# A change to a kernel

A Trainium2 kernel in raw Bass. Each change is traced through the code before it is run; then its result is given, and at the end why.

## The inputs

From the reference program:

~~~python
D_MODEL = 1024
BATCH = 1
SEQ = 512
DEPTH = 2
CONF_WIDTH = 512
CONF_KERNEL = 31
SC_WIDTH = 512
SC_KERNEL = 3
MLA_HEADS = 8
QK_NOPE = 64
QK_ROPE = 32
V_HEAD = 64
Q_LORA = 384
KV_LORA = 256
MLA_WIDTH = MLA_HEADS * V_HEAD
ROPE_THETA = 10000.0
Q_BLOCK = 128
N_BRANCH = 3
LN_EPS = 1e-5
RMS_EPS = 1e-6
DEEPNORM_ALPHA = (2 * DEPTH) ** 0.25
DEEPNORM_BETA = (8 * DEPTH) ** -0.25
ADA_SCALE = 0.5
IN_SIZES = (2 * CONF_WIDTH, CONF_WIDTH, 3 * SC_WIDTH, SC_WIDTH, Q_LORA, KV_LORA, QK_ROPE, MLA_WIDTH, N_BRANCH * D_MODEL)
D_IN = 2 * CONF_WIDTH + CONF_WIDTH + 3 * SC_WIDTH + SC_WIDTH + Q_LORA + KV_LORA + QK_ROPE + MLA_WIDTH + N_BRANCH * D_MODEL
CTX_LEN = 256
GRID_W = 64
N_MIXERS = 2
EXPAND = 2
D_INNER = EXPAND * D_MODEL
MLSTM_HEADS = 4
MLSTM_HEAD_DIM = D_INNER // MLSTM_HEADS
CHUNK = 64
CONV_K = 3
FOURIER_GROUPS = 8
FOURIER_GROUP_DIM = D_INNER // FOURIER_GROUPS
N_MLSTM_LAYERS = (DEPTH + 1) // 2
N_FOURIER_LAYERS = DEPTH // 2
EPS = 1e-6
H = MLSTM_HEADS
def setup_inputs(seed=0):
    out = dict(first_inputs(seed))
    for name, value in second_inputs(seed + 1).items():
        if name != "x":
            out[name + "_2"] = value
    return out
def setup_inputs(seed=0):
    import zlib
    import numpy as np
    out = dict(_drawn_inputs(seed))
    spreads = {}
    factors = {'b_ada': 8.0,
     'conv_a_w': 2.808,
     'conv_a_b': 8.0,
     'ln_a_g': 8.0,
     'ln_a_b': 8.0,
     'q_norm_g': 8.0,
     'kv_norm_g': 8.0,
     'w_uq': 8.0,
     'w_ukv': 4.372,
     'w_c_out': 4.558,
     'm_conv_b_2': 3.446,
     'm_b_i_2': 8.0}
    for name, (base, spread) in spreads.items():
        noise = np.random.default_rng([zlib.crc32(name.encode()), seed]).standard_normal(out[name].shape)
        drawn = base * np.exp(spread * noise) if base else spread * noise
        out[name] = __import__('jax').numpy.asarray(drawn.astype(out[name].dtype))
    for name, factor in factors.items():
        out[name] = (out[name] * factor).astype(out[name].dtype)
    return out
~~~

## The kernel

This version passes the check below. Parts that the changes do not touch are left out, as marked.

~~~python
from contextlib import ExitStack
import numpy as np
import concourse.bass as bass
from concourse import mybir
F32 = mybir.dt.float32
F32R = mybir.dt.float32r
I32 = mybir.dt.int32
ACT = mybir.ActivationFunctionType
ALU = mybir.AluOpType
AX = mybir.AxisListType.X
D = 1024
KT = D // 128
S = 512
# ... lines 14 to 22 left out
SM_SCALE = (NOPE + ROPE) ** -0.5
CTX = 256
SEQ = CTX + S
# ... lines 26 to 28 left out
MH = 4
DH = E2 // MH
NC = DH // 128
# ... lines 32 to 36 left out
POOL_PIECE = 256
# ... lines 38 to 66 left out
class Count:
# ... lines 68 to 75 left out
    def also(self, *label):
        assert label not in self.at, label
        self.at[label] = self.n
    def when(self, *label):
        return self.known[label] if self.known is not None else 1
def program(nc, io, known):
    ctx = ExitStack()
    with ctx:
# ... lines 84 to 93 left out
        R_T, R_Q, R_V, R_C = 138 * KB, 148 * KB, 180 * KB, 196 * KB
        T = 2 * KB
# ... lines 96 to 135 left out
        ident, mask, ones = (at(R_C + T + 512 * i, [128, 128]) for i in range(3))
# ... lines 137 to 144 left out
        eps_ln, eps_rms = at(o_small, [128, 1]), at(o_small + 32, [128, 1])
        scale1 = at(o_small + 64, [128, 2, KT])
        mx, nb, ri = (at(o_small + 128 + 32 * i, [128, 2]) for i in range(3))
        rs, eps_x, spare = at(o_small + 224, [128, 4]), at(o_small + 256, [128, 1]), at(o_small + 288, [128, 1])
# ... lines 149 to 156 left out
        banks = [ctx.enter_context(nc.psum_tensor(f"bank{i}", [128, 512], F32)) for i in range(8)]
        x_park = nc.dram_tensor("x_park", [KT, 128, S], F32, kind="Internal").ap()
        pe_done, act_done, dve_done = sem("pe_done"), sem("act_done"), sem("dve_done")
# ... lines 160 to 162 left out
        shift_landed, scale_landed = ([[sem(f"{n}_landed{g}{half}") for half in range(2)] for g in range(4)] for n in ("shift", "scale"))
        own_landed, first_vec_landed = sem("own_landed"), sem("first_vec_landed")
        ada_sums, ada_taken = sem("ada_sums"), sem("ada_taken")
        c_landed, vec_landed, ident_landed, causal_landed, pos_landed = (sem(f"{n}_landed") for n in ("c", "vec", "ident", "causal", "pos"))
# ... lines 167 to 186 left out
        g_F = [at((100 + 3 * i) * KB, [128, SEQ]) for i in range(2)]
        g_M = [at((106 + 3 * i) * KB, [128, SEQ]) for i in range(2)]
# ... lines 189 to 193 left out
        y_b = at(132 * KB, [128, NC, S])
# ... lines 195 to 198 left out
        g_G = at(o_acc, [128, SEQ])
        s_f = at(o_acc, [128, SEQ])
        h_c = at(164 * KB, [128, 4, DH])
        yH, yL = at(172 * KB, [128, NC, S], F32R), at(180 * KB, [128, NC, S], F32R)
        t2 = [at((188 + 2 * i) * KB, [128, S]) for i in range(4)]
        mask_b = at(R_C, [128, 128])
        m_cols = at(R_C + 512, [128, 4, 4, 8])
# ... lines 206 to 226 left out
        xc_park = nc.dram_tensor("xc_park", [MH, NC, 128, S], F32, kind="Internal").ap()
# ... lines 228 to 231 left out
        xm_back, xc_back, s_back = sem("xm_back"), sem("xc_back"), sem("s_back")
# ... lines 233 to 250 left out
        AB = {key: BASE_A + i for i, key in enumerate(A_ORDER)}
# ... lines 252 to 267 left out
        def Z_BANK(h): return 1 if h else 0
# ... lines 269 to 272 left out
        cp, ca, cd = (Count(known and known[i]) for i in range(3))
        p, a, d = cp.mark, ca.mark, cd.mark
        P, A, Dn = cp.when, ca.when, cd.when
# ... lines 276 to 302 left out
        ADA_AT = [[46 + 32 * m // len(part) for m in range(len(part))] for part in ADA_PRODUCTS]
# ... lines 304 to 306 left out
        ADA_DONE = [[max(m for m, t in enumerate(tiles) if t == k) for k in range(len(order))] for tiles, order in zip(ADA_TILE, ADA_ORDER)]
# ... lines 308 to 311 left out
        def _(sp):
# ... lines 313 to 371 left out
            for n, source in enumerate(A_SOURCE):
# ... lines 373 to 379 left out
        def _(pool):
            def low_part(b, slot):
                pool.wait_ge(weights_hi, b + 1)
                for i in range(0, BLK, POOL_PIECE):
                    part = slice(i, i + POOL_PIECE)
                    low = pool.tensor_tensor(w_lo[slot][:, part], w_raw[slot][:, part], w_hi[slot][:, part].bitcast(F32), ALU.subtract)
                low.then_inc(weights_lo, 1)
            def key_value_low(b):
                pool.wait_ge(weights_hi, b + 1)
                for n in range(4):
                    t, i = n // 2, 4 * (n % 2)
                    part = slice(POOL_PIECE * n, POOL_PIECE * (n + 1))
                    low, high = (w[b % RING][:, part].rearrange("p (h c) -> p h c", h=4) for w in (w_lo, w_hi))
                    low = pool.tensor_tensor(low, by_head(w_raw[b % RING])[:, i:i + 4, t, :], high.bitcast(F32), ALU.subtract)
                low.then_inc(weights_lo, 1)
            def key_rope_low(b):
                pool.wait_ge(weights_hi, b + 1)
                high, raw = (w[:].rearrange("p (t c) -> p t c", c=128) for w in (hi_of(b), raw_of(b)))
                for t in (0, KT // 2):
                    tiles = slice(t, t + KT // 2)
                    low = pool.tensor_tensor(high[:, tiles, 0:64], raw[:, tiles, 64:128], high[:, tiles, 64:128].bitcast(F32), ALU.subtract)
                low.then_inc(weights_lo, 1)
            for b in range(B_UKV(0)):
# ... lines 403 to 406 left out
                for i in range(0, BLK, POOL_PIECE):
                    part = slice(i, i + POOL_PIECE)
                    low = pool.tensor_tensor(lo_of(b)[:, part], raw_of(b)[:, part], hi_of(b)[:, part].bitcast(F32), ALU.subtract)
# ... lines 410 to 428 left out
            for b in range(BASE_A, BASE_B):
                low_part(b, b % RING)
                for h in range(MH):
                    for c in range(NC):
                        if (h or c < 3) and b == ((AB["x", h, 3],) * 2 + (AB["q", h, 0], AB["q", h, 1]) if h else (AB["x", 1, 0], AB["gates", 1], AB["x", 1, 2], AB["q", 0, 1]))[c]:
                            pool.wait_ge(act_done, A("xcH", h, c))
                            for i in range(0, SEQ, POOL_PIECE):
                                part = slice(i, i + POOL_PIECE)
                                low = pool.tensor_tensor(xcL[:, c, part], c_acc[c % 2][:, part], xcH[:, c, part].bitcast(F32), ALU.subtract)
# ... lines 438 to 442 left out
        def _(act):
# ... lines 444 to 466 left out
            def first_u(j):
# ... lines 468 to 470 left out
                act.activation(uH[:, j, :], x[:, j, :], ACT.Identity, bias=ada[:, 0, j:j + 1], scale=scale1[:, 0, j:j + 1])\
                    .then_inc(act_done, a(0, "uH", j))
            act.dma_start(vec[:, 0:FIRST_VEC], io["vectors"][:, 0:FIRST_VEC]).then_inc(first_vec_landed, 16)
            act.dma_start(ident[:], io["ident"]).then_inc(ident_landed, 16)
# ... lines 475 to 477 left out
            act.activation(c_t[:], c_in[:], ACT.Tanh, scale=0.5).then_inc(act_done, a("c_tanh"))
# ... lines 479 to 484 left out
            def root_ahead():
                act.activation(spare[:], eps_rms[:], ACT.Sqrt).then_inc(act_done, a())
# ... lines 487 to 494 left out
            def norm_squares(tiles, js, cols, label, tmp=tmp, ready=None):
                for j in js:
# ... lines 497 to 501 left out
                    act.activation(tmp[j % n][:, 0:cols], tiles[:, j, :], ACT.Square).then_inc(act_done, a(*label, "sq", j))
# ... lines 503 to 508 left out
            def norm_std(cols, n, label, tmp=tmp, bank=3):
                act.wait_ge(pe_done, P(*label, "sq", n - 1))
                if cols == S:
                    cols = S // 4
                act.activation(tmp[2][:, 0:cols], banks[bank][:, 0:cols], ACT.Sqrt, bias=eps_rms[:], scale=1.0 / (128 * n))\
                    .then_inc(act_done, a(*label, "std"))
            def norm_high(hi, j, cols, shift, label, tmp=tmp):
                act.wait_ge(dve_done, Dn(*label, "scaled", j))
                act.activation(hi[:, j, :], tmp[3 + j % 2][:, 0:cols], ACT.Identity, bias=shift).then_inc(act_done, a(*label, "uH", j))
            def x_source(l, i): return io["x"][i] if l == 0 else x_park[i]
            for l in range(L1):
# ... lines 520 to 554 left out
                act.activation(tmp[2][:, 0:128], banks[2][:, 0:128], ACT.Sqrt, bias=eps_rms[:], scale=1.0 / QL).then_inc(act_done, a(l, "q_std"))
# ... lines 556 to 565 left out
                act.activation(tmp[0][:], banks[2][:], ACT.Sqrt, bias=eps_rms[:], scale=1.0 / KVL).then_inc(act_done, a(l, "kv_std"))
# ... lines 567 to 587 left out
                def exp_unit():
# ... lines 589 to 597 left out
                    act.activation(prob[:, u % 2, 0:n], banks[3 + u % 2][:, 0:n], ACT.Exp, bias=nb[:, u % 2:u % 2 + 1],
                                   scale=SM_SCALE, accum_out=rs[:, u % 4:u % 4 + 1]).then_inc(act_done, a(l, "exp", u))
                def scale_unit(u):
                    n = (UNITS[u][0] + 1) * 128
                    act.wait_ge(dve_done, Dn(l, "rsum", u))
                    act.activation(prob[:, u % 2, 0:n], prob[:, u % 2, 0:n], ACT.Copy, scale=ri[:, u % 2:u % 2 + 1]).then_inc(act_done, a(l, "scaled", u))
# ... lines 604 to 609 left out
                def first_tap(j):
                    act.wait_ge(dve_done, Dn(l, "a", j))
                    act.activation(a_acc[:, j, :], a_pad[:, j, 0:S], ACT.Identity, bias=V("conv_a_b", l, j), scale=V("conv_a_w", l, j * TAPS_A))\
# ... lines 613 to 634 left out
                for j in range(NA):
                    def mid(j=j):
# ... lines 637 to 639 left out
                        act.activation(tmp[j % 2][:], banks[0][:], ACT.Tanh, scale=0.5).then_inc(act_done, a(l, "a2", j))
# ... lines 641 to 647 left out
                for j in range(NA):
                    for k, name in enumerate(("xb", "gc", "gb", "bg")):
                        def mid(j=j, k=k, name=name):
# ... lines 651 to 655 left out
                            if name == "bg":
# ... lines 657 to 660 left out
                                act.activation(tmp[0][:], banks[k % 2][:], ACT.Tanh, scale=0.5).then_inc(act_done, a(l, "bg", j))
# ... lines 662 to 665 left out
                for j in range(NA):
                    def mid(j=j):
# ... lines 668 to 672 left out
                        act.activation(tmp[0][:], banks[j % 2][:], ACT.Tanh, scale=0.5).then_inc(act_done, a(l, "ag", j))
                        split_to(B_AG(l) + j + 1 + RING)
                    units(24 + j, mid)
                for j in range(NA):
                    def mid(j=j):
                        act.wait_ge(pe_done, P(l, "cg", j))
                        act.wait_ge(dve_done, Dn(l, "csilu", j - 1) if j else Dn(l, "ag", NA - 1))
                        act.activation(tmp[0][:], banks[j % 2][:], ACT.Tanh, scale=0.5).then_inc(act_done, a(l, "cg", j))
# ... lines 681 to 685 left out
                def c_high(j):
# ... lines 687 to 689 left out
                    act.activation(cH[:, j, :], c_silu[:, j, :], ACT.Copy, scale=0.5).then_inc(act_done, a(l, "cH", j))
                def merge_gate(j, k):
# ... lines 692 to 697 left out
                    act.activation(sig[3 * c + k][:], banks[(3 * c + k) % 2][:], ACT.Tanh, scale=0.5)\
# ... lines 699 to 706 left out
                act.activation(tmp[2][:, 0:128], banks[3][:, 0:128], ACT.Sqrt, bias=eps_ln[:], scale=1.0 / WA).then_inc(act_done, a(l, "a_std"))
# ... lines 708 to 711 left out
                for j in range(NA):
# ... lines 713 to 715 left out
                    act.activation(a_acc[:, j, :], a_acc[:, j, :], ACT.Identity, bias=V("ln_a_b", l, j), scale=V("ln_a_g", l, j))\
                        .then_inc(act_done, a(l, "a_affine", j))
                    act.wait_ge(act_done, A(l, "a_affine", j))
                    act.activation(tmp[j % 2][:], a_acc[:, j, :], ACT.Tanh, scale=0.5).then_inc(act_done, a(l, "a_tanh", j))
                merge_gate(0, 2)
                for j in range(NA):
                    act.wait_ge(dve_done, Dn(l, "a_out", j))
                    act.activation(aH[:, j, :], a_acc[:, j, :], ACT.Copy, scale=0.25).then_inc(act_done, a(l, "aH", j))
# ... lines 724 to 729 left out
                for q in range(4):
# ... lines 731 to 736 left out
                    for n in range(6):
                        act.wait_ge(pe_done, P(l, "yb", 2 * q + n // 3, n % 3))
                        split_to(B_Y(l) + 9 * q + 6 + (n + 1) // 2 + RING)
                        if n >= 4:
# ... lines 741 to 743 left out
                            act.activation(mH[:, j, :], sig[3 * c][:], ACT.Copy, scale=0.5).then_inc(act_done, a(l, "mH", j))
# ... lines 745 to 775 left out
                act.activation(tmp[2][:, 0:128], banks[3 + l][:, 0:128], ACT.Sqrt, bias=eps_x[:], scale=1.0 / D).then_inc(act_done, a(l, "x_std"))
# ... lines 777 to 810 left out
            def first_taps(c):
# ... lines 812 to 816 left out
                act.activation(acc[:, 0:CTX], line_pad[c % 2][:, 0:CTX], ACT.Identity, bias=V("m_conv_b", 0, c), scale=w(3)).then_inc(act_done, a())
                act.activation(acc[:, CTX:].rearrange("p (r w) -> p r w", w=GW), grid_pad[c % 2][:, 0:GR, 0:GW], ACT.Identity,
                               bias=V("m_conv_b", 0, c), scale=w(0)).then_inc(act_done, a("first_taps", c))
# ... lines 820 to 822 left out
            def xc_high(h, c):
                act.wait_ge(dve_done, Dn("xc", h, c))
                act.dma_start(xc_park[h, c], c_acc[c % 2][:, CTX:]).then_inc(xc_parked[c % 2], 16)
# ... lines 826 to 828 left out
            def last_input():
# ... lines 830 to 844 left out
                act.dma_start(xc_park[0, 3], c_acc[1][:, CTX:]).then_inc(xc_parked[1], 16)
# ... lines 846 to 854 left out
            act.activation(spare[:], eps_rms[:], ACT.Tanh).then_inc(act_done, a())
# ... lines 856 to 882 left out
            for h in range(MH):
# ... lines 884 to 918 left out
                for e in range(NC):
                    act.wait_ge(pe_done, P("k", h, e))
                    latents, context = KEY_BANK[e % 2]
                    act.activation(kH[:, e, CTX:], banks[latents][:], ACT.Copy, scale=DH ** -0.5).then_inc(act_done, a("kH", h, e))
                    act.activation(kH[:, e, 0:CTX], banks[context][:, 0:CTX], ACT.Copy, scale=DH ** -0.5).then_inc(act_done, a("kcH", h, e))
# ... lines 924 to 946 left out
                        xc_tanh(1, 2)
                        pads(1, 3)
                    xc_high(h + 1, 2)
                    score_out(h, 2)
                    score_out(h, 3)
                    continue
                for i in range(4):
                    if i == 3:
                        act.wait_ge(dve_done, Dn("g_G_row", 1))
                        act.activation(g_G[32:40, :], g_Mb[0:8, :], ACT.Copy).then_inc(act_done, a("g_G_low"))
                    score_out(h, i)
                    if i == 0:
                        act.wait_ge(dve_done, Dn("g_abs"))
# ... lines 960 to 981 stand in the diff
                    act.wait_ge(act_done, A("g_row", h, 1))
                    for k in range(2):
                        bias = m_cols[:, i, k, 4 * k + h:4 * k + h + 1]
                        act.activation(w_dir[:, k, d0:d1], w_dir[:, k, d0:d1], ACT.Exp, bias=bias).then_inc(act_done, a())
                        spans = [(0, d0)] if k == 0 else [(0, CTX), (d1, SEQ)]
                        for lo, hi in spans:
                            if lo < hi:
                                act.activation(w_dir[:, k, lo:hi], g_row[:, k, lo:hi], ACT.Exp, bias=bias).then_inc(act_done, a())
                    ca.also("w_dir", h, i)
                def values(tiles):
                    for t in tiles:
                        act.wait_ge(pe_done, P("v_t", h, t))
                        if h and t == 0:
                            act.wait_ge(pe_done, P("pv", h - 1, 3))
                        act.activation(vH[:, t, :], banks[V_BANK[t]][:], ACT.Copy).then_inc(act_done, a("vH", h, t))
                def o_tanh(i):
                    act.wait_ge(pe_done, P("o", h, i))
                    act.wait_ge(dve_done, Dn("ya", *divmod(NC * h + i - 1, NC)) if h or i else Dn("m_cols"))
                    act.activation(t2[0][:], banks[O_BANK(h)][:], ACT.Tanh, scale=0.5).then_inc(act_done, a("o", h, i))
                    split_to(B_Z(h) + 2 * i + 1 + RING)
                def z_tanh(i):
                    act.wait_ge(pe_done, P("z", h, i))
                    act.activation(t2[1][:], banks[Z_BANK(h)][:], ACT.Tanh, scale=0.5).then_inc(act_done, a("z", h, i))
                    split_to(B_Z(h) + 2 * i + 2 + RING)
                def turned(i):
                    act.wait_ge(pe_done, P("p_t", h, i))
                    if h or i:
                        act.wait_ge(pe_done, P("pv", *divmod(4 * h + i - 1, 4)))
                    act.activation(ptH[:, 0:CTX], banks[2][:, 0:CTX], ACT.Copy).then_inc(act_done, a())
                    act.activation(ptH[:, CTX:], banks[3][:], ACT.Copy).then_inc(act_done, a("ptH", h, i))
                def y_high(c):
                    act.wait_ge(dve_done, Dn("y", h, c))
                    if h:
                        act.wait_ge(pe_done, P("out", h - 1, KT - 1))
# ... lines 1016 to 1021 stand in the diff
                z_tanh(0)
                if h == 0:
                    values((4, 5))
                turned(0)
                weights_dir(1)
                o_tanh(1)
                turned(1)
                weights_dir(2)
                z_tanh(1)
                turned(2)
                weights_dir(3)
                o_tanh(2)
                turned(3)
                z_tanh(2)
                act.wait_ge(dve_done, Dn("h_c", h, 3))
                act.activation(h_sd[:], h_mv[:, :, 1], ACT.Sqrt, bias=eps_rms[:]).then_inc(act_done, a("h_std", h))
# ... lines 1038 to 1052 left out
                for j in range(KT):
                    if j == 6 and h + 1 < MH:
                        g_rows_out(h + 1)
# ... lines 1056 to 1079 left out
            def fz_evac(g):
# ... lines 1081 to 1083 left out
                act.activation(f_b[:], banks[5][:, 0:HP], ACT.Copy, scale=V("not_first")).then_inc(act_done, a("f_b", g))
                if g + 1 == FG:
                    half_out()
                for c in range(2):
# ... lines 1088 to 1092 left out
                    act.activation(f_s[c][:], banks[c][:], ACT.Tanh, scale=0.5).then_inc(act_done, a("fz", g, c))
                    split_to(B_FZ(g) + c + 1 + RING)
            def fy_high(g):
                for c in range(2):
# ... lines 1097 to 1100 left out
                    act.activation(fyH[:, 2 * g + c, :], f_s[c][:], ACT.Copy, scale=0.5).then_inc(act_done, a("fyH", g, c))
            def half_out():
                act.wait_ge(dve_done, Dn("half_y"))
                act.activation(half_yH[:], half_t[:], ACT.Copy, scale=0.5).then_inc(act_done, a("half_yH"))
# ... lines 1105 to 1134 left out
        def _(dve):
            def wd(*label):
                dve.wait_ge(dve_done, Dn(*label) if label else cd.n)
            def wa(*label):
                dve.wait_ge(act_done, A(*label))
# ... lines 1140 to 1145 left out
            def low_of(scale, dst, src, hi, *label):
                dve.scalar_tensor_tensor(dst, src, scale, hi.bitcast(F32), ALU.mult, ALU.subtract).then_inc(dve_done, d(*label))
# ... lines 1148 to 1150 left out
            dve.memset(eps_rms[:], RMS_EPS).then_inc(dve_done, d("consts"))
# ... lines 1152 to 1162 left out
            def ada_folded(row, bias, first, n, slot):
                for m in range(4):
                    part, at = slice(32 * m, 32 * (m + 1)), 16 * slot
                    dve.tensor_tensor(ada[part, row, first:first + n], banks[7][part, at + m:at + 4 * n:4],
                                      V("b_ada", bias, first, n)[part, :], ALU.add).then_inc(dve_done, d())
            def fold_table():
                dve.tensor_tensor(fold[:, 0:32], ident[:, 0:32], ident[:, 32:64], ALU.add).then_inc(dve_done, d())
                for m in (2, 3):
                    wd()
                    dve.tensor_tensor(fold[:, 0:32], fold[:, 0:32], ident[:, 32 * m:32 * (m + 1)], ALU.add).then_inc(dve_done, d())
# ... lines 1173 to 1175 left out
            def products(block):
                l, at = divmod(block, PER_LAYER)
                before = len(ADA_PRODUCTS[0]) * l
                while made[0] < before + len(ADA_PRODUCTS[l]) and ADA_AT[l][made[0] - before] <= at:
# ... lines 1180 to 1191 left out
                    if tile == KT - 1:
                        ada_quarter(acc, slot)
                        if m == len(ADA_PRODUCTS[l]) - 1:
                            cd.also("ada_quarters", l)
# ... lines 1196 to 1221 left out
            def first_out(g):
# ... lines 1223 to 1225 left out
                shift, scale = (banks[7][:, at:at + 64:32] for at in (128, 192))
                dve.tensor_tensor(ada[:, 0, 2 * g:2 * g + 2], shift, V("b_ada", 0, 2 * g, 2), ALU.add).then_inc(dve_done, d())
                dve.tensor_tensor(scale1[:, 0, 2 * g:2 * g + 2], scale, scale1[:, 1, 2 * g:2 * g + 2], ALU.add).then_inc(dve_done, d("first_out", g))
# ... lines 1229 to 1253 left out
            def norm_recip(cols, label, tmp=tmp):
                wa(*label, "std")
                if cols == S:
# ... lines 1257 to 1259 left out
                dve.reciprocal(tmp[2][:, 0:cols], tmp[2][:, 0:cols]).then_inc(dve_done, d())
                wd()
            def norm_parts(tiles, hi, lo, js, cols, shift, label, tmp=tmp, ready=None, rstd=None):
                def low_part(j):
                    wa(*label, "uH", j)
                    dve.scalar_tensor_tensor(lo[:, j, :], tmp[3 + j % 2][:, 0:cols], shift(j), hi[:, j, :].bitcast(F32),
                                             ALU.add, ALU.subtract).then_inc(dve_done, d(*label, "uL", j))
                for j in js:
# ... lines 1268 to 1271 left out
                    dve.scalar_tensor_tensor(tmp[3 + j % 2][:, 0:cols], tiles[:, j, :], scale1[:, 1, j:j + 1],
                                             rstd[:] if rstd else tmp[2][:, 0:cols], ALU.mult, ALU.mult).then_inc(dve_done, d(*label, "scaled", j))
# ... lines 1274 to 1297 left out
            def frames():
# ... lines 1299 to 1302 left out
                cd.also("frames")
            def spread_gates(h):
# ... lines 1305 to 1310 left out
                for n, v in enumerate(parts):
# ... lines 1312 to 1315 left out
                cd.also("gate_w", h)
            for l in range(L1):
# ... lines 1318 to 1351 left out
                def turned_keys(bank):
# ... lines 1353 to 1360 left out
                    for half in (slice(64, 96), slice(96, 128)):
                        dve.tensor_tensor(tmp[2][half, :], tmp[3][64:96, :], tmp[4][64:96, :], ALU.add).then_inc(dve_done, d())
                    cd.also(l, "k_rope")
# ... lines 1364 to 1442 left out
                for j in range(NA):
# ... lines 1444 to 1467 left out
                    def mid(j=j):
# ... lines 1469 to 1472 left out
                        cd.also(l, "bsilu", j)
# ... lines 1474 to 1579 left out
            def conv(h, c, first=0, last=12):
# ... lines 1581 to 1608 left out
                if last == len(order):
                    cd.also("conv", h, c)
# ... lines 1611 to 1624 left out
            for c in range(1, NC):
                conv(0, c, 0, 3)
                if c == 3:
                    cd.also("last_line")
# ... lines 1629 to 1638 left out
            for h in range(MH):
# ... lines 1640 to 1659 left out
                for e in range(NC):
                    latents, context = KEY_BANK[e % 2]
                    wa("kcH", h, e)
                    for k, (bank, lo, hi) in enumerate(((banks[latents], CTX, SEQ), (banks[context], 0, CTX))):
# ... lines 1664 to 1688 left out
                for lo, hi in ((0, CTX), (CTX, SEQ)):
                    v = tile[0:8, lo:hi]
                    yield v if k == 0 else v[:, ::-1]
            for k in range(2):
                for op, src, dst in ((ALU.add, g_lf, g_F[k]), (ALU.max, None, g_M[k])):
                    if op is ALU.max:
                        wd()
                        G = g_G if k == 0 else g_Mb
                        dve.tensor_tensor(G[0:8, :], g_in[0:8, :], g_F[k][0:8, :], ALU.subtract).then_inc(dve_done, d("g_G_row", k))
                        src = G
                        wd()
                    last = 0.0
                    for s_v, o_v, one in zip(spans(k, src), spans(k, dst), (g_one[0:8, 0:CTX], g_one[0:8, CTX:])):
# ... lines 1702 to 1714 stand in the diff
                    wa("g_row", h, 1)
                for k, m in enumerate((mask, mask_b)):
                    dve.tensor_tensor(w_dir[:, k, d0:d0 + 128], g_row[:, k, d0:d0 + 128], m[:], ALU.add).then_inc(dve_done, d())
                cd.also("w_diag", h, i)
            def weigh(h, i):
                d0, d1 = CTX + 128 * i, CTX + 128 * (i + 1)
                if i == 0:
                    dve.wait_ge(s_back, 64 * (h + 1))
                wa("w_dir", h, i)
                for n, (k, lo, hi) in enumerate(((0, 0, d1), (1, 0, CTX), (1, d0, SEQ))):
                    dve.tensor_tensor_reduce(w_dir[:, k, lo:hi], w_dir[:, k, lo:hi], s_t[:, i, lo:hi], 1.0, 0.0,
                                             ALU.mult, ALU.add, den[:, n:n + 1]).then_inc(dve_done, d())
                wd()
# ... lines 1728 to 1731 left out
                for k in range(2):
                    dve.tensor_tensor(den[:, k:k + 1], den[:, k:k + 1], m_cols[:, i, 2 + k, 4 * k + h:4 * k + h + 1], ALU.max)\
# ... lines 1734 to 1746 left out
                cd.also("p_sum", h, i)
            for h in range(MH):
# ... lines 1749 to 1752 left out
                def gate_head(i):
                    wa("o", h, i)
                    if i == 0:
                        dve.wait_ge(xc_back, 16 * NC * (h + 1))
# ... lines 1757 to 1759 left out
                    twice_sigmoid_times(t2[1][:], t2[1][:], banks[Z_BANK(h)][:], "z_gate", h, i)
                    wd()
                    twice_sigmoid_times(y_a[:, i, :], t2[0][:], t2[1][:])
                    dve.scalar_tensor_tensor(y_b[:, i, :], y_b[:, i, :], V("m_skip", 0, n), t2[1][:], ALU.mult, ALU.mult)\
# ... lines 1764 to 1777 left out
                def head_out(c):
# ... lines 1779 to 1781 left out
                    dve.scalar_tensor_tensor(t, banks[4 + c % 2][:], V("m_ln_w", 0, NC * h + c), y_a[:, c, :], ALU.mult, ALU.mult)\
                        .then_inc(dve_done, d("h_y", h, c))
                    wd()
                    dve.tensor_tensor(t, t, y_b[:, c, :], ALU.add).then_inc(dve_done, d("y", h, c))
                    wa("yH", h, c)
                    low_of(0.25, yL[:, c, :], t, yH[:, c, :], "yL", h, c)
# ... lines 1788 to 1909 left out
        def _(pe):
# ... lines 1911 to 1917 left out
            def chunk(out, tiles, label, ends=(), middle=None):
                for n, (b, s, xh, xl) in enumerate(tiles):
# ... lines 1920 to 1928 left out
                if tiles[-1][0] in ends:
                    cp.also("block", tiles[-1][0])
# ... lines 1931 to 1935 left out
            def key_rope_chunk(l, middle):
# ... lines 1937 to 1945 left out
                cp.also("block", b)
            def first_chunks(out, b, labels, ready, xh=uH, xl=uL):
                for k in range(KT):
                    pe.wait_ge(dve_done, ready(k))
                    for n, bank in enumerate(out):
# ... lines 1951 to 1954 left out
                        if k == KT - 1:
                            mm.then_inc(pe_done, p(*labels[n]))
                            cp.also("block", b + n)
            def first_four(banks, labels):
                def step(k, n):
# ... lines 1960 to 1963 left out
                    if k == KT - 1:
                        mm.then_inc(pe_done, p(*labels[n]))
                        cp.also("block", n)
# ... lines 1967 to 1997 left out
            def spread(bank, quarters, label):
                pe.wait_ge(dve_done, Dn(*label, "rstd"))
                for j in range(4):
                    row = ident[:, 32 * j:32 * j + 1].to_broadcast([128, 32])
# ... lines 2002 to 2013 left out
            def norm_sums(js, cols, label, tmp=tmp, bank=3):
                for j in js:
# ... lines 2016 to 2020 left out
                    pe.matmul(banks[bank][:, 0:cols], ones[:], tile[:, 0:cols], start=(j == 0), stop=(j == KT - 1))\
# ... lines 2022 to 2039 left out
            def first_columns(g):
# ... lines 2041 to 2043 left out
                pe.transpose(banks[7][:, 128:256], first_rows[g][:], ident[:]).then_inc(pe_done, p("first_columns", g))
# ... lines 2045 to 2048 left out
            for l in range(L1):
# ... lines 2050 to 2101 left out
                cp.also("block", b)
                cp.also("block", b + 1)
# ... lines 2104 to 2128 left out
                def turn_unit(u):
# ... lines 2130 to 2133 left out
                    for t in range(i + 1):
                        mm = pe.transpose(banks[5][:, t * 128:(t + 1) * 128], prob[:, u % 2, t * 128:(t + 1) * 128], ident[:])
# ... lines 2136 to 2160 left out
                for j in range(NA):
                    for k, name in enumerate(("xb", "gc", "gb", "bg")):
# ... lines 2163 to 2199 left out
                cp.also(l, "a_mean")
# ... lines 2201 to 2248 left out
            def pair(b, slots, lat, con, bank_pair, label, free, end, middle=None):
# ... lines 2250 to 2253 left out
                for n, s in enumerate(slots):
# ... lines 2255 to 2261 left out
                if end:
                    cp.also("block", b)
# ... lines 2264 to 2292 left out
            def gate_x(h, c):
# ... lines 2294 to 2296 left out
                for bank, first, n in ((banks[7], CTX, S // 2), (banks[6], 0, CTX // 2)):
                    for half in range(2):
                        part = xm_f[c % 2][:, first + n * half:first + n * (half + 1)]
                        for k in range(2):
                            row = 64 * half + 32 * k
                            mm = pe.matmul(bank[row:row + 8, n * half:n * (half + 1)], gate_v[h % 2][:, c, 8 * k:8 * k + 8], part, start=False, stop=False)
# ... lines 2303 to 2327 left out
            for k in range(KT):
                pe.wait_ge(dve_done, Dn("n0", "uL", k))
                for c in range(2):
                    mm = product(banks[c][:], *w_at(AB["x", 0, c], k), uH[:, k, :], uL[:, k, :], k == 0, k == KT - 1)
                    if k == KT - 1:
                        mm.then_inc(pe_done, p("xm", 0, c))
                        cp.also("block", AB["x", 0, c])
            for c in (2, 3):
                xm(0, c, None if c == 3 else lambda: gates_of_two(0, 0))
            for h in range(MH):
# ... lines 2338 to 2346 left out
                for k in range(NC):
                    pe.wait_ge(*((xc_low, NC * h + k if h else k + 1) if h or k < 3 else (dve_done, Dn("last_low"))))
                    for e in range(3 if h else 2):
# ... lines 2350 to 2361 left out
                        if k == NC - 1:
                            mm.then_inc(pe_done, p("q", h, e))
                            if e == 1:
                                cp.also("block", b)
# ... lines 2366 to 2388 left out
                            gate_k(h, NC - 1)
                        qh, ql = qH[:, k, 128 * i:128 * (i + 1)], qL[:, k, 128 * i:128 * (i + 1)]
                        product(banks[latents][:], qh, ql, kH[:, k, CTX:], kL[:, k, CTX:], k == 0, k == NC - 1)
                        mm = product(banks[context][:, 0:CTX], qh, ql, kH[:, k, 0:CTX], kL[:, k, 0:CTX], k == 0, k == NC - 1)
                    mm.then_inc(pe_done, p("scores", h, i))
                    if more and h and i == 0:
                        xm(h + 1, 3)
            def o_chunk(h, i):
                if h or i:
                    pe.wait_ge(*((act_done, A("o", h, i - 1)) if i else (dve_done, Dn("x2", h - 1, 4))))
                else:
                    pe.wait_ge(act_done, A("s", MH - 1, 2))
                u_chunk(banks[O_BANK(h)], B_Z(h) + 2 * i, ("o", h, i))
# ... lines 2402 to 2431 stand in the diff
                        if t >= 4:
                            pe.wait_ge(dve_done, Dn("vL", h, t - 4))
                        elif t >= 2:
                            pe.wait_ge(act_done, A("g_row", h, 1))
                        elif h:
                            pe.wait_ge(dve_done, Dn("x2", h - 1, 6 + t))
                        for c in range(NC):
                            mm = pe.transpose(banks[V_BANK[t]][:, 128 * c:128 * (c + 1)], xm_t[:, c, 128 * t:128 * (t + 1)], ident[:])
                        mm.then_inc(pe_done, p("v_t", h, t))
                def turn(i):
                    pe.wait_ge(dve_done, Dn("p_sum", h, i))
                    pe.wait_ge(dve_done, Dn("ptL", h, i - 1) if i else Dn("vL", h, 3))
                    for t in range(6):
                        bank, o = (banks[2], t) if t < 2 else (banks[3], t - 2)
                        mm = pe.transpose(bank[:, 128 * o:128 * (o + 1)], p_sum[:, 128 * t:128 * (t + 1)], ident[:])
                    mm.then_inc(pe_done, p("p_t", h, i))
                def weighted_values(i):
                    pe.wait_ge(dve_done, Dn("ptL", h, i))
                    pe.wait_ge(dve_done, Dn("h_c", h, i - 2) if i >= 2 else Dn("vL", h, 5))
                    for t in range(6):
                        mm = product(banks[4 + i % 2][:], ptH[:, 128 * t:128 * (t + 1)], ptL[:, 128 * t:128 * (t + 1)],
                                     vH[:, t, :], vL[:, t, :], t == 0, t == 5)
                    mm.then_inc(pe_done, p("pv", h, i))
                def turn_back(c):
                    pe.wait_ge(dve_done, Dn("h_y", h, c - 2) if c >= 2 else Dn("h_n", h, 3))
# ... lines 2457 to 2464 stand in the diff
                    o_chunk(h, 0)
                    values((4, 5))
                z_chunk(h, 0)
                turn(0)
                if h == 0:
                    values((4, 5))
                o_chunk(h, 1)
                weighted_values(0)
                turn(1)
                z_chunk(h, 1)
                weighted_values(1)
                turn(2)
                o_chunk(h, 2)
# ... lines 2478 to 2487 left out
                for c in range(NC):
                    pe.wait_ge(dve_done, Dn("yL", h, c))
                    for j in range(4):
                        b = B_W(h) + j // 2
                        if c == 0:
                            if j < 2:
                                pe.wait_ge(*((dve_done, Dn("z_gate", h, 3)) if W_BANK[j] == Z_BANK(h) else (act_done, A("o", h, 3))))
                            pe.wait_ge(weights_lo, b + 1)
                        wh, wl = w_at(b, 4 * (j % 2) + c)
                        mm = product(banks[W_BANK[j]][:], wh, wl, yH[:, c, :], yL[:, c, :], c == 0, c == NC - 1)
                        if c == NC - 1:
                            mm.then_inc(pe_done, p("out", h, j))
                            if j % 2:
                                cp.also("block", b)
                for j in range(4, KT):
                    pe.wait_ge(dve_done, Dn("x2", h, j - 4))
                    b = B_W(h) + j // 2
                    chunk(banks[W_BANK[j % 4]][:], [(b, 4 * (j % 2) + c, yH[:, c, :], yL[:, c, :]) for c in range(NC)], ("out", h, j),
                          (b,) if j % 2 else ())
                    if j == 5 and h + 1 < MH:
                        g_rows(h + 1)
# ... lines 2509 to 2526 left out
            def st2(g):
# ... lines 2528 to 2530 left out
                for bank, part, table in ((4, 0, 0), (5, 1, 4)):
                    if g == 0 and bank > 4:
                        pe.wait_ge(dve_done, Dn("f_uL", 1, bank - 5))
                    for t in range(4):
                        mm = product(banks[bank][:, 0:HP], f_yH[:, t, 128 * part:128 * (part + 1)], f_yL[:, t, 128 * part:128 * (part + 1)],
# ... lines 2536 to 2564 left out
            for j in range(KT):
# ... lines 2566 to 2582 left out
                cp.also("block", b + 1)
            sums_of_two(("nf",), f_sum, f_s[(KT - 1) % 2])
            spread(banks[3], f_rstd, ("nf",))
    return cp.at, ca.at, cd.at
# ... lines 2587 to 2591 left out
def block_of(tiles):
    b = np.zeros((128, BLK), np.float32)
    for i, t in enumerate(tiles):
        b[:, i * 128:(i + 1) * 128] = t
    return b
def layer_blocks(g, l):
# ... lines 2598 to 2600 left out
    part = {n: w[:, off[i]:off[i + 1]] for i, n in enumerate(("a", "ag", "b", "bg", "q", "kv", "kr", "cg", "mg"))}
    swap = np.r_[ROPE // 2:ROPE, 0:ROPE // 2]
    out = [block_of(t) for t in tiles_of(part["q"])] + [block_of(t) for t in tiles_of(part["kv"])]
    kr = np.zeros((D, 128), np.float32)
    kr[:, 64:96], kr[:, 96:128] = part["kr"], part["kr"][:, swap]
# ... lines 2606 to 2611 left out
    a = tiles_of(part["a"])
    for j in range(NA):
        out += [block_of(a[NA + j]), block_of(a[j])]
    b, bg = tiles_of(part["b"]), tiles_of(part["bg"])
    for j in range(NA):
        out += [block_of(b[j]), block_of(b[2 * NA + j]), block_of(b[NA + j]), block_of(bg[j])]
    out += [block_of(t) for t in tiles_of(part["ag"])] + [block_of(t) for t in tiles_of(part["cg"])]
    mg = tiles_of(part["mg"])
# ... lines 2620 to 2628 left out
def vectors_of(g):
    v = np.zeros((128, NVEC), np.float32)
    def put(name, l, cols):
        v[:cols.shape[0], VEC[name, l]:VEC[name, l] + cols.shape[1]] = cols
# ... lines 2633 to 2712 left out
def layout(inputs):
# ... lines 2714 to 2720 left out
    out = {
# ... lines 2722 to 2727 left out
        "ident": np.eye(128, dtype=np.float32),
# ... lines 2729 to 2745 left out
~~~

## The check

Each version is built for the chip and then run in the instruction-level simulator with its race detector on. The run must end, and the outputs must be finite and agree with the reference within bounds. A version can fail by a data race, a semaphore race, a deadlock, NaN or inf, wrong values, a read of memory that it has not written, or a refusal by the build. The simulator fills memory that was never written with NaN and refuses most reads of bytes that still belong to an earlier tile.

## Change 1, to the kernel above

~~~diff
--- before.py
+++ after.py
@@ -960,22 +960,25 @@
                         act.activation(g_e[0:8, :], g_e[0:8, :], ACT.Exp).then_inc(act_done, a("g_exp"))
                         act.wait_ge(act_done, A("g_exp"))
                         act.activation(g_e[0:8, :], g_e[0:8, :], ACT.Ln, bias=ones[0:8, 0:1]).then_inc(act_done, a("g_ln"))
+            act.activation(spare[:], eps_rms[:], ACT.Exp).then_inc(act_done, a())
             act.wait_ge(s_parked, 64 * MH)
             load_s(0)
-            act.wait_ge(dve_done, Dn("m_cols"))
-            act.activation(m_cols[:, :, 2:4, :], m_cols[:, :, 2:4, :], ACT.Exp, scale=-1.0).then_inc(act_done, a("guard"))
             def g_rows_out(h):
                 for k in range(2):
                     act.wait_ge(pe_done, P("g_row", h, k))
                     act.activation(g_row[:, k, CTX:], banks[4 + k][:], ACT.Copy).then_inc(act_done, a())
                     act.activation(g_row[:, k, 0:CTX], banks[2 + k][:, 0:CTX], ACT.Copy).then_inc(act_done, a("g_row", h, k))
+            g_rows_out(0)
+            act.wait_ge(dve_done, Dn("m_cols"))
+            act.activation(m_cols[:, :, 2:4, :], m_cols[:, :, 2:4, :], ACT.Exp, scale=-1.0).then_inc(act_done, a("guard"))
             for h in range(MH):
-                for c in range(NC):
-                    if h:
-                        act.wait_ge(dve_done, Dn("yL", h - 1, c))
-                    act.dma_start(y_b[:, c, :], xc_park[h, c]).then_inc(xc_back, 16)
-                if h == 0:
-                    g_rows_out(0)
+                def load_y():
+                    for c in range(NC):
+                        if h:
+                            act.wait_ge(dve_done, Dn("yL", h - 1, c))
+                        act.dma_start(y_b[:, c, :], xc_park[h, c]).then_inc(xc_back, 16)
+                if h:
+                    load_y()
                 def weights_dir(i):
                     d0, d1 = CTX + 128 * i, CTX + 128 * (i + 1)
                     act.wait_ge(dve_done, Dn("w_diag", h, i))
@@ -1016,6 +1019,8 @@
                     act.activation(yH[:, c, :], t2[2 + c % 2][:], ACT.Copy, scale=0.25).then_inc(act_done, a("yH", h, c))
                 weights_dir(0)
                 values(range(4))
+                if h == 0:
+                    load_y()
                 o_tanh(0)
                 if h:
                     values((4, 5))
@@ -1702,13 +1707,13 @@
                         dve.tensor_tensor_scan(o_v, one, s_v, last, ALU.mult, op).then_inc(dve_done, d())
                         wd()
                         last = dst[0:8, CTX - 1:CTX] if k == 0 else dst[0:8, 0:1]
-            cd.also("g_G")
+            for k in range(2):
+                dve.tensor_tensor(g_F[k][0:8, CTX:], g_F[k][0:8, CTX:], g_M[k][0:8, CTX:], ALU.add).then_inc(dve_done, d("g_m", k))
             wp("cols")
-            cols = banks[4][:, 0:128].rearrange("p (i k r) -> p i k r", i=4, k=4)
+            cols = banks[Z_BANK(0)][:, 0:128].rearrange("p (i k r) -> p i k r", i=4, k=4)
             dve.tensor_scalar(m_cols[:, :, 0:2, :], cols[:, :, 0:2, :], -1.0, None, ALU.mult).then_inc(dve_done, d())
             dve.tensor_copy(m_cols[:, :, 2:4, :], cols[:, :, 2:4, :]).then_inc(dve_done, d("m_cols"))
             dve.wait_ge(mask_landed, 16)
-            wa("guard")
             def diag(h, i):
                 d0 = CTX + 128 * i
                 if i == 0:
@@ -2402,30 +2407,26 @@
             def z_chunk(h, i):
                 if h or i:
                     pe.wait_ge(dve_done, Dn("z_gate", h, i - 1) if i else Dn("x2", h - 1, 5))
+                else:
+                    pe.wait_ge(dve_done, Dn("m_cols"))
                 u_chunk(banks[Z_BANK(h)], B_Z(h) + 2 * i + 1, ("z", h, i))
             o_chunk(0, 0)
-            pe.wait_ge(act_done, A("s", MH - 1, 3))
-            pe.wait_ge(dve_done, Dn("g_G"))
-            for i in range(4):
-                part = slice(CTX + 128 * i, CTX + 128 * (i + 1))
-                for k, rows in enumerate(g_M):
-                    o = 32 * i + 8 * k
-                    pe.transpose(banks[4][:, o:o + 8], rows[0:8, part], ident[0:8, 0:8])
-                for k, rows in enumerate(g_M):
-                    o = 32 * i + 8 * (2 + k)
-                    pe.matmul(banks[4][:, o:o + 8], g_F[k][0:8, part], ident[0:8, 0:8], start=True, stop=False)
-                    mm = pe.matmul(banks[4][:, o:o + 8], rows[0:8, part], ident[0:8, 0:8], start=False, stop=True)
-            mm.then_inc(pe_done, p("cols"))
             def g_rows(h):
-                pe.wait_ge(dve_done, Dn("h_y", h - 1, NC - 1) if h else Dn("m_cols"))
-                if h == 0:
-                    pe.wait_ge(act_done, A("g_G_low"))
+                pe.wait_ge(*((dve_done, Dn("h_y", h - 1, NC - 1)) if h else (act_done, A("g_G_low"))))
                 for k in range(2):
                     r = 32 * k + 4 * k + h
                     one_hot = ident[32 * k:32 * k + 8, r:r + 1].to_broadcast([8, 128])
                     rows = g_G[32 * k:32 * k + 8, :]
                     pe.matmul(banks[4 + k][:], one_hot, rows[:, CTX:], start=True, stop=True)
                     pe.matmul(banks[2 + k][:, 0:CTX], one_hot, rows[:, 0:CTX], start=True, stop=True).then_inc(pe_done, p("g_row", h, k))
+            pe.wait_ge(act_done, A("s", MH - 1, 3))
+            g_rows(0)
+            pe.wait_ge(dve_done, Dn("g_m", 1))
+            for i in range(4):
+                for k, rows in enumerate(g_M + g_F):
+                    o = 32 * i + 8 * k
+                    mm = pe.transpose(banks[Z_BANK(0)][:, o:o + 8], rows[0:8, CTX + 128 * i:CTX + 128 * (i + 1)], ident[0:8, 0:8])
+            mm.then_inc(pe_done, p("cols"))
             for h in range(MH):
                 def values(tiles):
                     for t in tiles:
@@ -2457,8 +2458,6 @@
                     for i in range(4):
                         mm = pe.transpose(banks[4 + c % 2][:, 128 * i:128 * (i + 1)], h_c[:, i, 128 * c:128 * (c + 1)], ident[:])
                     mm.then_inc(pe_done, p("h_t", h, c))
-                if h == 0:
-                    g_rows(0)
                 pe.wait_ge(xm_back, 16 * NC * (h + 1))
                 values(range(4))
                 if h:
~~~

### Trace

1. The hunks, in order.
- Act 960: adds a warm-up `Exp` from `eps_rms` into `spare`. `g_rows_out(0)` (banks 2 to 5 into `g_row`) moves ahead of `Dn("m_cols")` and "guard". The `y_b` loads (`xc_back`) become `load_y`.
- Act 1016: `load_y()` for h = 0 comes after `values(range(4))`.
- DVE 1702: the label "g_G" goes. `g_F[k] += g_M[k]` is added on columns `CTX:` ("g_m"). `cols` is read from `banks[Z_BANK(0)]` = bank 0 instead of bank 4. `wa("guard")` is removed.
- PE 2402: `z_chunk(0, 0)` waits for "m_cols". `g_rows(0)` waits for "g_G_low" only and runs before the columns. The columns become 16 transposes into bank 0 behind `Dn("g_m", 1)`.
- PE 2457: the old `g_rows(0)` call is removed.

2. The new write to `spare`. Can it collide with an earlier write? The previous printed writer is `act.activation(spare[:], eps_rms[:], ACT.Tanh)` at line 854, on the same engine. Between the two, act executes `act.wait_ge(act_done, A("g_exp"))`. That count lies above the Tanh's increment, so the earlier write is complete. No printed line reads `spare`. `eps_rms` is set by DVE at "consts", long before. Later writers of `spare` in the left-out lines follow self-waits such as `A("g_row", h, 1)`. Closed.

3. Removal of `wa("guard")`. "guard" rewrites `m_cols[:, :, 2:4, :]` on act. The DVE reader is `dve.tensor_tensor(den..., m_cols[:, i, 2 + k, ...], ALU.max)` in `weigh`, after `wa("w_dir", h, i)`. The act order is now `g_rows_out(0)` (four increments), "guard", then `weights_dir(0)`, whose `ca.also("w_dir", 0, 0)` has a higher `act_done` count than "guard". The Trainium skill, "PSUM — Partial Sum Buffer", states that ScalarE's queue is strict FIFO and that an increment attached to an engine instruction fires on completion. So reaching "w_dir" covers "guard". Act's own bias `m_cols[:, i, k, ...]` has k in 0..1, which "guard" does not touch. The act wait `Dn("m_cols")` precedes it in any case. The line `wa("w_dir", h, i)` settles this.

4. The in-place add on `g_F`. Its inputs come from the scans, each followed by `wd()`. The last scan (k = 1, max, second span) is waited on just before the add. `g_F[k]` was last read by "g_G_row" k, followed by `wd()`. The two adds touch different tiles: `g_F` at 100 and 103 KB, `g_M` at 106 and 109 KB. Both operands start at partition 0 in SBUF, which is legal for DVE. PE reads `g_F` and `g_M` after `Dn("g_m", 1)`, whose count exceeds that of ("g_m", 0). Does act's `g_G_low` copy read anything rewritten here? It reads `g_Mb` and writes `g_G[32:40]`; the adds write only `g_F`. No conflict.

5. Values of the columns. `g_M + g_F` is a list of four: k = 0, 1 are `g_M`, k = 2, 3 are `g_F` (now F + M). The offset is `o = 32 * i + 8 * k`: i = 0 gives 0, 8, 16, 24; i = 2 gives 64 to 88; i = 3 gives 96 to 120, ending at 128. The old code placed `g_M` at `8 * k` and F + M at `8 * (2 + k)`, the same slots of `"p (i k r)"`. Each transpose is fp32, [8, 128] to [128, 8], with `ident[0:8, 0:8]`, the form the removed block used for `g_M`. Nothing accumulates, so the written-bits do not matter. All 128 columns are written before the read. The sum is the same, F + M.

6. Is bank 0 free when the transposes write it? `Z_BANK(0)` = 0. PE has passed `A("s", MH - 1, 3)` first. In the passing code `z_chunk(0, 0)` wrote bank 0 with no wait of its own, behind "s", "g_G", "m_cols", "g_G_low" and the waits in `values`. The new transposes sit behind "s" (3, 3), "g_G_low" and "g_m". On DVE, "g_m" follows every instruction of the earlier head loop, so earlier DVE reads of bank 0 are complete. On act, "s" (3, 3) is the last printed PSUM evacuation before this block. Only `o_chunk(0, 0)` has a PE output still unread, in `O_BANK(0)`. The definition of `O_BANK` is left out. Passing code ran `z_chunk(0, 1)` and `o_chunk(0, 1)` under separate waits ("z_gate", "o"), which works only for distinct banks. Bank 0 is free.

7. The next writer of bank 0. `z_chunk(0, 0)` now has `pe.wait_ge(dve_done, Dn("m_cols"))`, which covers both DVE reads of `cols`. `values(range(4))` comes earlier on PE and writes `V_BANK[t]`, with no wait for t = 0, 1 at h = 0. `V_BANK` is left out. For h > 0, t = 0, 1 wait on ("x2", h − 1, 6 + t), while O and Z wait on ("x2", h − 1, 4) and 5. With `Z_BANK(h)` = 1 this fits V banks apart from 0 and 1. Tiles 2, 3 wait on "g_row", which concerns banks 2 to 5. For h = 0, `values((4, 5))` follows `z_chunk`. The printed lines show no early write to bank 0.

8. `g_rows(0)` without `Dn("m_cols")`. It writes banks 4, 5, 2, 3. Bank 4 no longer holds `cols`. Score banks are released by `A("s", 3, 3)`. `g_G[0:8]` is written at "g_G_row" 0. "g_G_low" waits for `Dn("g_G_row", 1)`, a higher count, so PE is ordered after that write and after all earlier DVE PSUM reads. Is "g_G_low" before "s" (3, 3)? It is issued at h = 0, i = 3, earlier on act. Ordered through `A("g_G_low")`.

9. `g_rows_out(0)` earlier on act. It writes `g_row`, whose address is left out. It previously followed `Dn("m_cols")`; it now follows `P("g_row", 0, k)`, hence "g_G_row" 1, and `s_parked`. If `g_row` shared bytes with `g_F`, `g_M` or `g_Mb`, it would race with the last scans and the transposes. The printed tiles do not show such an overlap. Act reads banks 2 to 5 while PE writes bank 0, a different bank.

10. `load_y`. For h = 0 it moves later, past `Dn("m_cols")` and `Dn("w_diag", 0, 0)`, so its guards only grow. The counts stay four DMAs of 16 per head: `xc_back` is awaited at 64, 128, 256 for h = 0, 1, 3. `gate_head(0)` waits for "o" (0, 0), which act issues after `load_y`. Unchanged for h > 0.

11. Cycles. PE: "s", "g_G_low", `g_rows(0)`, "g_m", "cols". DVE reaches "g_m" with no printed wait on PE's new position, then `wp("cols")`, "m_cols". Act: "g_row", then "m_cols". Then `diag` waits on "g_row" from act, already passed. Act's `values` needs "v_t", which PE issues behind `xm_back` and "g_row". Every wait has a producer that does not depend on it. "g_G" has no remaining printed user, and "guard" is still marked.

12. Weighing. No printed line yields a fault. The riskiest new access is the reuse of bank 0 for `cols`, closed on entry by "s" and "g_m" and on exit by `pe.wait_ge(dve_done, Dn("m_cols"))` in `z_chunk`. The remaining exposure lies in the unprinted placement of `g_row` and `V_BANK`, where a failure would be a data race. The forecast is a pass.

Verdict before the run: it passes the check (chance of passing: 77 in 100).

### Result

The version passed the check.

## Why change 1 passed

A near version failed with a data race:

~~~text
PsumBankConflict: PSUM bank conflict (core 0): Activation READ(bank2) and the earlier DVE READ(bank2) both use PSUM bank 2, partitions 0-31, and nothing orders them: the earlier instruction is DVE instruction #1572 and engine Activation is only synchronized with DVE instructions through #1566.
Prior Instruction I-8538 : DVE TensorCopy out=[dt.float32@t174_201216_222_set+16:[[128, 128], [32, 4], [1, 16]]] in=[dt.float32@bank2_set+272:[[512, 128], [32, 4], [1, 16]]]  update:S[dve_done]++1
[cut]
~~~

From that version to this one:

~~~diff
--- before.py
+++ after.py
@@ -1711,5 +1711,5 @@
                 dve.tensor_tensor(g_F[k][0:8, CTX:], g_F[k][0:8, CTX:], g_M[k][0:8, CTX:], ALU.add).then_inc(dve_done, d("g_m", k))
             wp("cols")
-            cols = banks[2][:, CTX:CTX + 128].rearrange("p (i k r) -> p i k r", i=4, k=4)
+            cols = banks[Z_BANK(0)][:, 0:128].rearrange("p (i k r) -> p i k r", i=4, k=4)
             dve.tensor_scalar(m_cols[:, :, 0:2, :], cols[:, :, 0:2, :], -1.0, None, ALU.mult).then_inc(dve_done, d())
             dve.tensor_copy(m_cols[:, :, 2:4, :], cols[:, :, 2:4, :]).then_inc(dve_done, d("m_cols"))
@@ -2408,4 +2408,6 @@
                 if h or i:
                     pe.wait_ge(dve_done, Dn("z_gate", h, i - 1) if i else Dn("x2", h - 1, 5))
+                else:
+                    pe.wait_ge(dve_done, Dn("m_cols"))
                 u_chunk(banks[Z_BANK(h)], B_Z(h) + 2 * i + 1, ("z", h, i))
             o_chunk(0, 0)
@@ -2423,6 +2425,6 @@
             for i in range(4):
                 for k, rows in enumerate(g_M + g_F):
-                    o = CTX + 32 * i + 8 * k
-                    mm = pe.transpose(banks[2][:, o:o + 8], rows[0:8, CTX + 128 * i:CTX + 128 * (i + 1)], ident[0:8, 0:8])
+                    o = 32 * i + 8 * k
+                    mm = pe.transpose(banks[Z_BANK(0)][:, o:o + 8], rows[0:8, CTX + 128 * i:CTX + 128 * (i + 1)], ident[0:8, 0:8])
             mm.then_inc(pe_done, p("cols"))
             for h in range(MH):
@@ -2432,6 +2434,4 @@
                             pe.wait_ge(dve_done, Dn("vL", h, t - 4))
                         elif t >= 2:
-                            if h == 0 and t == 2:
-                                pe.wait_ge(dve_done, Dn("m_cols"))
                             pe.wait_ge(act_done, A("g_row", h, 1))
                         elif h:
~~~

The exposed place was the PSUM bank that holds `cols`. `g_rows_out(0)` now runs before `act.wait_ge(dve_done, Dn("m_cols"))`, so act's reads of `banks[4 + k]` and `banks[2 + k][:, 0:CTX]` have no order against DVE's reads of `cols`. The version holds because `cols = banks[Z_BANK(0)][:, 0:128]` is bank 0, outside banks 2 to 5, and because the added `pe.wait_ge(dve_done, Dn("m_cols"))` holds back `z_chunk(0, 0)`.

The near version kept `cols` in `banks[2][:, CTX:CTX + 128]`. I-8538 is its `tensor_copy` marked "m_cols": offset 272 = 256 + 16, four runs of 16. The message names the act side as a read of bank 2 but its instruction line is cut; it is likely the copy of `banks[2][:, 0:CTX]` in `g_rows_out(0)`, which waits on `P("g_row", 0, 0)` only. Columns 0 to 255 and 272 onward are disjoint and both accesses are reads, yet they conflict. The Trainium skill, "PSUM — Partial Sum Buffer", states that two engines on one bank and 32-partition quadrant collide, reads and disjoint columns included. The message agrees. That version's `Dn("m_cols")` wait in `values` held only PE.

In the original kernel `cols` shared bank 4 with `g_rows`, protected by the `Dn("m_cols")` waits on PE and act. The simulator pass settles nothing about the chip.

The trace in hindsight. Steps 6, 7 and 9 decided it: bank 0 is apart from banks 2 to 5, and `Dn("m_cols")` guards its next writer. Step 9 named only PE's writes, never DVE's read of `cols` against act's reads, the pair of engines and reads that the near version's message names. Step 6 says of "s" (3, 3) "the last printed PSUM evacuation": the body of `score_out` is left out, so that evacuation is inferred from its name. Steps 2, 6, 7, 9 and 11 rested on left-out lines (`spare` writers, `O_BANK`, `V_BANK`, `g_row`, DVE waits). The run found no race or cycle there, which settles those doubts for the simulator only. Four details of the trace are wrong without changing its verdict. Step 8 places "g_G_low" at h = 0, but the loop that marks it follows a branch that calls `xc_high(h + 1, 2)` and ends in `continue`, and the label carries no head, so it is issued once, at the last head, just before `score_out(h, 3)`; it still precedes "s" (3, 3). Step 6 says that only `o_chunk(0, 0)` has an unread PE output, but `g_rows(0)` now runs before the transposes, so its banks 2 to 5 may be unread too; bank 0 is not among them. Step 10 says that the `y_b` loads of h = 0 move past `Dn("m_cols")`, but they already followed that wait before the change. Step 2 puts the `Tanh` write to `spare` at line 854; by the markers it is line 855.

To carry over. When a PSUM evacuation moves ahead of a wait on another engine, list by bank, not by column, what each engine touches in the uncovered window, reads against reads included. Then check that the next TensorE writer of a reused bank waits for its last reader.
